# A change to a kernel

A Trainium2 kernel in Tile. Each change is traced through the code before it is run; then its result is given, and at the end why.

## The inputs

From the reference program:

~~~python
D_MODEL = 2048
BATCH = 1
SEQ = 256
DEPTH = 1
CTX_LEN = 256
GRID_W = 64
N_DIR = 2
D_MIX = D_MODEL
SSD_WIDTH = D_MIX // 2
GDN_WIDTH = D_MIX - SSD_WIDTH
SSD_HEAD_DIM = 64
SSD_HEADS = SSD_WIDTH // SSD_HEAD_DIM
SSD_GROUPS = 2
SSD_HEADS_PER_GROUP = SSD_HEADS // SSD_GROUPS
SSD_STATE = 128
SSD_CONV_DIM = SSD_WIDTH + 2 * SSD_GROUPS * SSD_STATE
GDN_HEAD_DIM = 128
GDN_HEADS = GDN_WIDTH // GDN_HEAD_DIM
GDN_CONV_DIM = 3 * GDN_WIDTH
CONV_K = 5
CHUNK = 128
EPS = 1e-6
OFF_XBC = D_MIX
OFF_DT = OFF_XBC + SSD_CONV_DIM
OFF_QKV = OFF_DT + N_DIR * SSD_HEADS
OFF_BETA = OFF_QKV + GDN_CONV_DIM
OFF_ALPHA = OFF_BETA + N_DIR * GDN_HEADS
IN_DIM = OFF_ALPHA + N_DIR * GDN_HEADS
DEPTH_2 = 2
ATTN_WIDTH = D_MODEL // 2
CONV_WIDTH = D_MODEL - ATTN_WIDTH
N_HEADS = 8
HEAD_DV = ATTN_WIDTH // N_HEADS
HEAD_DK = HEAD_DV // 2
N_CONV_GROUPS = 8
CONV_K_2 = 3
D_FF = 4 * D_MODEL
NUM_BUCKETS = 32
MAX_DISTANCE = 128
MAX_EXACT = NUM_BUCKETS // 2
Q_BLOCK = 128
NEG = -1e30
def setup_inputs(seed=0):
    out = dict(first_inputs(seed))
    for name, value in second_inputs(seed + 1).items():
        if name != "x":
            out[name + "_2"] = value
    return out
def setup_inputs(seed=0):
    import zlib
    import numpy as np
    out = dict(_drawn_inputs(seed))
    spreads = {}
    factors = {'conv_ssd_b': 4.064,
     'ssd_d': 2.739,
     'gdn_norm_w': 3.864,
     'q_norm_g_2': 7.083,
     'k_norm_g_2': 5.802,
     'lambda_q1_2': 2.673,
     'subln_g_2': 4.763}
    for name, (base, spread) in spreads.items():
        noise = np.random.default_rng([zlib.crc32(name.encode()), seed]).standard_normal(out[name].shape)
        drawn = base * np.exp(spread * noise) if base else spread * noise
        out[name] = jnp.asarray(drawn.astype(out[name].dtype))
    for name, factor in factors.items():
        out[name] = (out[name] * factor).astype(out[name].dtype)
    return out
~~~

## The kernel

This version passes the check below. Parts that the changes do not touch are left out, as marked.

~~~python
import heapq
import math
from contextlib import ExitStack, nullcontext
import numpy as np
import concourse.bass as bass
import concourse.tile as tile
from concourse import mybir
from concourse._compat import with_exitstack
F32 = mybir.dt.float32
FR = mybir.dt.float32r
I32 = mybir.dt.int32
AF = mybir.ActivationFunctionType
ALU = mybir.AluOpType
AX = mybir.AxisListType
PSUM = bass.MemoryType.PSUM
DRAM = bass.MemoryType.DRAM
D = 2048
T = 256
NK = D // 128
EPS = 1e-6
NEG = -1e30
FFT = 4 * D // 128
CW, HW = 1024, 512
WB, WX = (2, 2), 4
CONSTS = ["ident", "ones", "negf", "negb", "m16f", "m16b", "m32f", "m32b", "bm16"]
class Kern:
    def __init__(self, ctx, tc, a, out, dbg):
        self.ctx, self.tc, self.nc, self.a, self.out, self.dbg = ctx, tc, tc.nc, a, out, dbg or {}
        mk = lambda name, bufs, **kw: ctx.enter_context(tc.tile_pool(name=name, bufs=bufs, **kw))
        self.cp = mk("cp", 1)
        self.xp = mk("xp", 4)
        self.wr, self.wh, self.wl = mk("wr", 3), mk("wh", WB[0] * CW // HW), mk("wl", WB[1] * CW // HW)
        self.s8 = mk("s8", 8)
        self.wx, self.nblk, self.nhalf, self.share = None, 0, 0, SHARE
        self.dp = mk("dp", 2, space=DRAM)
        self.n = 0
    def scope1(self, stack):
        mk = lambda name, bufs, **kw: stack.enter_context(self.tc.tile_pool(name=name, bufs=bufs, **kw))
        self.lp, self.mx = mk("lp", 1), mk("mx", 1)
        self.sm = mk("sm", 2)
        self.pa, self.pb = mk("pa", 2, space=PSUM), mk("pb", 1, space=PSUM)
    def scope2(self, stack):
        mk = lambda name, bufs, **kw: stack.enter_context(self.tc.tile_pool(name=name, bufs=bufs, **kw))
        self.wx, self.c8p, self.s4, self.s2, self.s1 = mk("wx", CW // HW), mk("c8", 2), mk("s4", 11), mk("s2", 8), mk("s1", 6)
        self.sm = mk("sm", 2)
        self.pa, self.pb = mk("pa", 2, space=PSUM), mk("pb", 4, space=PSUM)
    def m(self, shape, tag, dt=F32):
        self.n += 1
        return self.mx.tile(shape, dt, tag=tag, name=f"{tag}_{self.n}", bufs=SLOTS[tag])
    def pt(self, shape, tag):
        self.n += 1
        return self.pb.tile(shape, F32, tag=tag, name=f"p_{tag}_{self.n}", bufs=BANKS[tag])
    def spawn(self, gen, after=0.0):
        self.seq += 1
        heapq.heappush(self.due, (self.now + after, self.seq, gen))
    def drive(self, main):
        self.due, self.seq, self.now = [], 0, 0.0
        self.spawn(main)
        while self.due:
            self.now, _, gen = heapq.heappop(self.due)
            try:
                dt = next(gen)
            except StopIteration:
                continue
            self.spawn(gen, dt)
    def t8(self, shape, dt=F32):
        self.n += 1
        return self.s8.tile(shape, dt, tag="t8", name=f"t8_{self.n}")
    def c8(self):
        self.n += 1
        return self.c8p.tile([128, 2, 4, T], FR, tag="c8", name=f"c8_{self.n}")
    def t4(self, shape, dt=F32):
        self.n += 1
        return self.s4.tile(shape, dt, tag="t4", name=f"t4_{self.n}")
    def t2(self, shape, dt=F32):
        self.n += 1
        return self.s2.tile(shape, dt, tag="t2", name=f"t2_{self.n}")
    def t1(self, shape, dt=F32):
        self.n += 1
        return self.s1.tile(shape, dt, tag="t1", name=f"t1_{self.n}")
    def ts(self, shape, tag, dt=F32, bufs=None):
        self.n += 1
        kw = {} if bufs is None else {"bufs": bufs}
        return self.sm.tile(shape, dt, tag=tag, name=f"{tag}_{self.n}", **kw)
    def ct(self, shape, name, dt=F32):
        return self.cp.tile(shape, dt, tag=name, name=name)
    def lt(self, shape, name, dt=F32):
        return self.lp.tile(shape, dt, tag=name, name=name)
    def xt(self):
        self.n += 1
        return self.xp.tile([128, 4, T], F32, tag="x", name=f"x_{self.n}")
    def acc(self, shape):
        self.n += 1
        return self.pa.tile(shape, F32, tag="acc", name=f"acc_{self.n}")
    def ps(self, shape):
        self.n += 1
        return self.pb.tile(shape, F32, tag="ps", name=f"ps_{self.n}")
    def tap(self, name, ap):
        if name in self.dbg:
            self.nc.sync.dma_start(out=self.dbg[name], in_=ap)
    def tt(self, out, in0, in1, op=ALU.mult, eng=None):
        return (eng or self.nc.vector).tensor_tensor(out=out, in0=in0, in1=in1, op=op)
    def stt(self, out, in0, s, in1, op0, op1, eng=None):
        (eng or self.nc.vector).scalar_tensor_tensor(out=out, in0=in0, scalar=s, in1=in1, op0=op0, op1=op1)
    def tsc(self, out, in0, s1, op0, s2=None, op1=None, eng=None):
        e = eng or self.nc.vector
        if op1 is None:
            e.tensor_scalar(out=out, in0=in0, scalar1=s1, scalar2=None, op0=op0)
        else:
            e.tensor_scalar(out=out, in0=in0, scalar1=s1, scalar2=s2, op0=op0, op1=op1)
    def act(self, out, in_, func=AF.Copy, **kw):
        self.nc.scalar.activation(out=out, in_=in_, func=func, **kw)
    def mm(self, out, lhsT, rhs, start=True, stop=True, skip=False):
        return self.nc.tensor.matmul(out, lhsT, rhs, start=start, stop=stop, skip_group_check=skip)
    def transpose(self, out, in_):
        p = in_.shape[0]
        self.nc.tensor.transpose(out, in_, self.ident[:p, :p])
    def rsqrt(self, out, in_, mul, add, x, t):
        self.tsc(x, in_, mul, ALU.mult, add, ALU.add)
        self.tsc(out.bitcast(I32), x.bitcast(I32), 1, ALU.logical_shift_right)
        self.tsc(out.bitcast(I32), out.bitcast(I32), -1.0, ALU.mult, float(0x5F3759DF), ALU.add)
        for _ in range(3):
            self.tt(t, out, out)
            self.stt(t, t, -0.5, x, ALU.mult, ALU.mult)
            self.stt(out, t, 1.5, out, ALU.add, ALU.mult)
    def split(self, src, hi, lo, eng=None):
        self.act(hi, src)
        self.tt(lo, src, hi.bitcast(F32), ALU.subtract, eng=eng)
    def paced(self, out, in_):
        with self.tc.issue_after(self.last):
            self.nc.sync.dma_start(out=out, in_=in_)
    def block(self, ap, kt):
        self.n += 1
        raw = self.wr.tile([128, CW], F32, tag="raw", name=f"raw_{self.n}")
        self.last = self.nc.sync.dma_start(out=raw, in_=ap).ins
        eng = self.nc.gpsimd if self.share and self.nblk % self.share == self.share - 1 else None
        self.nblk += 1
        his, los = [], []
        for i in range(CW // HW):
            pool = self.wx if self.wx and self.nhalf % WX == 0 else self.wh
            self.nhalf += 1
            hi = pool.tile([128, HW], FR, tag="hi", name=f"hi_{self.n}_{i}")
            lo = self.wl.tile([128, HW], FR, tag="lo", name=f"lo_{self.n}_{i}")
            self.split(raw[:, i * HW:i * HW + HW], hi, lo, eng)
            for o, t in ((his, hi), (los, lo)):
                o += [t[:, j:j + CW // kt] for j in range(0, HW, CW // kt)]
        return his, los
    def proj_steps(self, w, nt, act, N=T, kts=range(NK), ps=None, fine=False):
        ps = self.acc([128, nt, N]) if ps is None else ps
        per_bank = max(1, 512 // N)
        kts = list(kts)
        kt = CW // (nt * 128)
        for k0 in range(0, len(kts), kt):
            hv, lv = self.block(next(w), kt)
            for kk in range(kt):
                i = k0 + kk
                sides = act(kts[i])
                last = i == len(kts) - 1
                for n in range(nt):
                    c = slice(n * 128, n * 128 + 128)
                    o = ps[n][:, 0] if isinstance(ps, list) else ps[:, n]
                    outs = [o[:, s * T:s * T + T] for s in range(len(sides))]
                    for s, (o, (ah, al)) in enumerate(zip(outs, sides)):
                        st = i == 0 and s == 0 and n % per_bank == 0
                        self.mm(o, hv[kk][:, c], ah, start=st, stop=False, skip=True)
                        self.mm(o, hv[kk][:, c], al, start=False, stop=False, skip=True)
                    for o, (ah, al) in zip(outs, sides):
                        self.mm(o, lv[kk][:, c], ah, start=False, stop=last, skip=True)
                if fine:
                    yield
            if not fine:
                yield ps
    def proj(self, *args, **kw):
        for ps in self.proj_steps(*args, **kw):
            pass
        return ps
    def proj_tok(self, w, act):
        ps = self.acc([128, 2, 512])
        kt = CW // 512
        for k0 in range(0, NK, kt):
            hv, lv = self.block(next(w), kt)
            for kk in range(kt):
                k = k0 + kk
                (ah, al), = act(k)
                for c in range(2):
                    s = slice(c * 128, c * 128 + 128)
                    self.mm(ps[:, c, :], ah[:, s], hv[kk], start=(k == 0), stop=False, skip=True)
                    self.mm(ps[:, c, :], al[:, s], hv[kk], start=False, stop=False, skip=True)
                    self.mm(ps[:, c, :], ah[:, s], lv[kk], start=False, stop=(k == NK - 1), skip=True)
        return ps
    def sumsq_add(self, ps, src, first, last):
        n = src.shape[1]
        sq = self.t4([128, 4, T]) if n == 4 else self.m([128, 2, T], "src")
        self.act(sq, src, AF.Square)
        if n == 2 and last:
            for k in range(2):
                i = self.mm(ps, self.ones, sq[:, k, :], start=first and k == 0, stop=k == 1)
            return i
        if n == 4:
            h = self.t2([128, 2, T])
            self.tt(h, sq[:, 0:2, :], sq[:, 2:4, :], ALU.add, eng=self.nc.gpsimd)
        else:
# ... lines 203 to 205 left out
        self.mm(ps, self.ones, f, start=first, stop=last)
    def sumsq_end(self, ps, count, out=None):
        r, x, t = ((self.t1([128, T]) if self.s1 else self.m([128, T], "b16")) for _ in range(3))
        r = out if out is not None else r
        self.rsqrt(r, ps, 1.0 / count, EPS, x, t)
        return r
    def setup(self):
        nc, a = self.nc, self.a
        fv = self.cp.tile([128, a["featv"].shape[1]], F32, tag="featv", name="featv")
        nc.sync.dma_start(out=fv, in_=a["featv"])
        o = 0
        for n, w in FEATV:
            setattr(self, n, fv[:, o:o + w])
            o += w
        self.spent = fv[:, 0:T]
        cs = self.cp.tile([128, 2, 128], F32, tag="consts", name="consts")
        nc.scalar.dma_start(out=cs, in_=a["consts"][:, 0:2, :])
        self.ident, self.ones = cs[:, 0, :], cs[:, 1, :]
    def setup_block1(self):
        nc, a = self.nc, self.a
        cs = self.lt([128, len(CONSTS) - 2, 128], "masks")
        nc.scalar.dma_start(out=cs, in_=a["consts"][:, 2:, :])
        for i, n in enumerate(CONSTS[2:]):
            setattr(self, n, cs[:, i, :])
        rv = self.m([128, a["rowv"].shape[1]], "cX")
        nc.gpsimd.dma_start(out=rv, in_=a["rowv"].rearrange("o w -> (o w)").partition_broadcast(128))
        o = 0
        for n, w in ROWV:
            setattr(self, n, rv[:, o:o + w])
            o += w
    def ada_prepare(self):
        cv = self.cvec.rearrange("p (k t) -> p k t", t=2)
        th = self.lt([128, NK, 2], "cth")
        self.act(th, cv, AF.Tanh, scale=0.5)
        self.stt(th, th, 1.0, cv, ALU.add, ALU.mult)
        self.tsc(th, th, 0.5, ALU.mult)
        st = self.lt([128, NK, 4], "cst", FR)
        self.split(th, st[:, :, 0:2], st[:, :, 2:4])
        self.cst, self.cth, self.nada = st, th, 0
        self.modT = self.lt([128, 48, 2], "modT")
        self.wada = iter([self.a["w_ada"][i] for i in range(96)])
    def ada(self, m0, bank, rings):
        ps = self.pt([4, 512], bank)
# ... lines 249 to 286 left out
        acc = accs[0]
        self.tt(acc, acc, accs[1], ALU.add, eng=self.nc.gpsimd)
# ... lines 289 to 294 left out
    def side_step(self):
        self.nside += 1
        if self.nside > SIDE0:
            self.share = SHZ
            if (self.nside - SIDE0) % SIDE in SIDK:
                next(self.side, None)
    def block1_inputs(self, early, got):
        nc = self.nc
        xs, r = [], []
        def first():
            ps = self.pt([128, 512], "pg")
            for j in range(4):
                if j < 2:
                    t = self.t8([128, 2, 4, T])
                    x = [t[:, 0], t[:, 1]]
                else:
                    x = [self.xt(), self.xt()]
                for s in range(2):
                    nc.sync.dma_start(out=x[s], in_=self.a["xc"][j, s])
                xs.append(x)
                yield
                for k in range(4 * j, 4 * j + 4):
                    sq = self.m([128, 2, T], "src")
                    for s in range(2):
                        self.act(sq[:, s], x[s][:, k % 4, :], AF.Square)
                    self.mm(ps, self.ones, sq.rearrange("p s t -> p (s t)"), start=(k == 0), stop=(k == NK - 1))
                yield
            q, x, t = (self.m([128, 512], "X"), self.m([128, 512], "g"), self.m([128, 512], "g"))
            self.rsqrt(q, ps, 1.0 / D, EPS, x, t)
            r.append(q)
        def along(m0, side):
            for i, dt in enumerate(self.ada(m0, "pc", RINGS)):
                if i % PUMP == 0:
                    next(side, None)
                yield dt
        self.u = [], []
        self.u_lat = self.pick(self.u[1])
        self.u_full = lambda k: self.pick(self.u[0])(k) + self.pick(self.u[1])(k)
        steps = []
        psc = self.lt([128, NK, 2], "psc")
        side = first()
        for j in range(4):
            yield from along(16 + 4 * j, side)
            if not j:
                for _ in side:
                    pass
                for i in range(0, len(early), 2):
                    ps = [self.acc([128, 1, 512]) if t == "acc" else self.pt([128, 1, 512], t) for t in early[i:i + 2]]
                    got += ps
                    steps.append(self.proj_steps(self.win, 2, self.u_full, 512, ps=ps, fine=True))
            m = slice(4 * j, 4 * j + 4)
            self.stt(psc[:, m, :], self.modT[:, 16 + 4 * j:20 + 4 * j, :], 1.0,
                     self.pre_w[:, m].unsqueeze(2).to_broadcast([128, 4, 2]), ALU.add, ALU.mult)
            for s in range(2):
                for k in range(4):
                    x, f = xs[j][s][:, k, :], 4 * j + k
                    self.stt(x, x, psc[:, f, s:s + 1], r[0][:, s * T:s * T + T], ALU.mult, ALU.mult)
            yield from along(4 * j, side)
            for _ in side:
                pass
            for s in range(2):
                u = self.t8([128, 2, 4, T], FR)
                for k in range(4):
                    x, f = xs[j][s][:, k, :], 4 * j + k
                    sh = self.modT[:, f, s:s + 1]
                    self.act(u[:, 0, k, :], x, AF.Identity, bias=sh)
                    self.stt(u[:, 1, k, :], x, sh, u[:, 0, k, :].bitcast(F32), ALU.add, ALU.subtract)
                self.u[s].append(u)
            side = (next(p) for p in steps for _ in range(4))
        for _ in side:
            pass
    @staticmethod
    def pick(pairs):
        return lambda k: [(pairs[k // 4][:, 0, k % 4, :], pairs[k // 4][:, 1, k % 4, :])]
    def small(self, ps):
        nc = self.nc
        fm = self.m([64, 512], "src")
        self.act(fm, ps[0:64, 0, :])
        pt = self.pt([128, 4, 64], "pt")
        for c in range(4):
            self.transpose(pt[:, c, :], fm[:, c * 128:c * 128 + 128])
        B = [128, 4, 64]
        x, e, p, z = (self.m(B, "b16") for _ in range(4))
        self.tt(x, pt, self.dtb.unsqueeze(1).to_broadcast(B), ALU.add)
        self.beta = self.lt([128, 4, 2, 8], "beta")
        bv = pt.rearrange("p c (d w) -> p c d w", d=2)[:, :, :, 24:32]
        self.tsc(self.beta, bv, -1.0, ALU.mult, 80.0, ALU.min)
        self.tsc(e, x, -1.0, ALU.mult)
        self.tt(e, e, x, ALU.min)
        self.act(e, e, AF.Exp)
        self.act(self.beta, self.beta, AF.Exp)
        self.tsc(p, e, 2.0, ALU.add)
        nc.vector.reciprocal(out=p, in_=p)
        self.tt(e, e, p)
        self.tt(z, e, e)
        self.tsc(p, z, 1.0 / 17, ALU.mult)
        for q in (15, 13, 11, 9, 7, 5, 3):
            self.stt(p, p, 1.0 / q, z, ALU.add, ALU.mult)
        self.stt(p, p, 1.0, e, ALU.add, ALU.mult)
        self.tsc(x, x, 0.0, ALU.max)
        self.dt = self.lt(B, "dt")
        self.stt(self.dt, p, 2.0, x, ALU.mult, ALU.add)
        self.tsc(self.beta, self.beta, 1.0, ALU.add)
        nc.vector.reciprocal(out=self.beta, in_=self.beta)
        rate = self.m([128, 64], "b16")
        self.act(rate, self.alog, AF.Exp)
        la = self.m(B, "b16")
        self.stt(la, self.dt, -1.0, rate.unsqueeze(1).to_broadcast(B), ALU.mult, ALU.mult)
        pc = self.pt(B, "pg")
        tri = self.m([128, 2, 128], "aq")
        self.act(tri[:, 0, :], self.negf, AF.Exp)
        self.act(tri[:, 1, :], self.negb, AF.Exp)
        self.mm(pc[:, :, 0:32], tri[:, 0, :], la[:, :, 0:32])
        self.mm(pc[:, :, 32:64], tri[:, 1, :], la[:, :, 32:64])
        self.cum = self.lt(B, "cum")
        self.act(self.cum, pc)
        pe = self.pt(B, "pg")
        self.mm(pe, self.ones, la)
        pr = self.pt([64, 512], "pt")
        for c in range(4):
            self.transpose(pr[:, c * 128:c * 128 + 128], self.cum[:, c, :])
        row = self.m([64, 512], "src")
        self.act(row, pr)
        self.rows = self.dp.tile([64, 512], F32, tag="rows", name="rows", bufs=1)
        nc.gpsimd.dma_start(out=self.rows, in_=row)
        self.dec = self.lt(B, "dec")
        self.act(self.dec, pe, AF.Exp)
        self.dend = self.lt(B, "dend")
        self.tt(self.dend, pe, self.cum, ALU.subtract)
        self.act(self.dend, self.dend, AF.Exp)
        self.eg = self.lt(B, "eg")
        self.act(self.eg, self.cum, AF.Exp)
    def conv_prepare(self):
        self.hw, self.hb = self.convw.rearrange("p (m k) -> p m k", k=5), self.convb
        for v in (self.convw, self.convb):
            self.tsc(v, v, 0.5, ALU.mult)
    def conv(self, ps, m, out, eng=None):
# ... lines 432 to 454 left out
    def tokens(self, src, out):
        pt = self.pt([128, 4, 128], "pt")
        for c in range(4):
            self.transpose(pt[:, c, :], src[:, c * 128:c * 128 + 128])
        self.act(out, pt)
    def sumsq_tok(self, out, src, tag="sqj"):
        j = self.ts([128, 128], tag, bufs=1)
        self.act(j, src, AF.Square, accum_out=out)
# ... lines 463 to 465 left out
        ps = yield from self.full(got)
        self.conv(ps, 8 + h, kT)
        self.tokens(kT, ktok)
        ps = yield from self.full(got)
# ... lines 470 to 472 left out
        for ps in self.proj_steps(self.win, 1, self.u_lat):
# ... lines 474 to 477 left out
    def gdn_head(self, h, kT, ktok, vtok, qT):
# ... lines 479 to 489 left out
        S = [128, 2, 4]
# ... lines 491 to 508 left out
        dnd = self.dp.tile([8, 128], F32, tag="dnd", name=f"dnd{h}")
# ... lines 510 to 516 left out
        AT = []
        dA = self.dp.tile([8, 129, 128], F32, tag="dA", name=f"dA{h}")
        for d in range(2):
# ... lines 520 to 525 left out
            A = self.m([128, 4, 128], "A")
# ... lines 527 to 530 left out
        Q = [64, 16, 16]
# ... lines 532 to 555 left out
        XT = bA
        nc.vector.tensor_copy(out=XT.rearrange("p a b -> p b a"), in_=X)
        dX = self.dp.tile([2, 64, 256], F32, tag="dX", name=f"dX{h}")
# ... lines 559 to 569 left out
        for d in range(2):
            X_, U = self.m(F4, "X"), self.m(F4, "U")
# ... lines 572 to 578 left out
        for l in (16, 32):
            Ws = []
            for d in range(2):
# ... lines 582 to 586 left out
                W = self.m(F4, "W")
# ... lines 588 to 604 left out
        for d in range(2):
            jp, ip = js[d], js[1 - d]
            W = self.m([128, 4, 64], "W64")
# ... lines 608 to 628 left out
        for step in range(4):
            cs = [order[d][step] for d in range(2)]
            R = self.m(P2, "gR")
# ... lines 632 to 654 left out
            V = self.m(P2, "gV")
            self.act(V, pv)
            yield 1.5
            if step < 3:
                pS = self.pt(P2, "pc")
                K = self.m(P2, "gK")
# ... lines 661 to 679 left out
    def gdn_out(self, h, o, rn):
        S = [128, 2]
# ... lines 682 to 696 left out
    def full(self, got):
        if got:
            return got.pop(0)
        ps = None
        for ps in self.proj_steps(self.win, 1, self.u_full, 512):
            yield YF
        return ps
    def ssd_proj(self, g, got=()):
# ... lines 705 to 718 left out
        ps = yield from self.full(got)
# ... lines 720 to 722 left out
        for ps in self.proj_steps(self.win, 1, self.u_lat):
            yield 4.0
        CT = self.m([128, 256], "qT")
        self.conv(ps, 34 + g, CT)
        self.spawn(self.ssd_group(g, xtok, BT, Btok, CT, y), 4.0)
    def ssd_group(self, g, xtok, BT, Btok, CT, y):
# ... lines 729 to 734 left out
        H = [128, 8, 64]
# ... lines 736 to 809 left out
    def gate(self, o):
        for ps in self.proj_steps(self.win, 2, self.u_lat):
            self.zb += 1
            self.side_step()
            yield YZ
        th = self.m([128, 2, T], TH[self.zb // 4 % len(TH)])
        self.act(th, ps, AF.Tanh, scale=0.5)
        self.stt(th, th, 1.0, ps, ALU.add, ALU.mult)
        while o() is None:
            yield 1.0
        self.stt(th, th, 0.5, o(), ALU.mult, ALU.mult)
        return th
    def split_scaled(self, src, scale, hi, lo):
        if scale.shape[1] == 1:
            self.act(hi, src, scale=scale)
            self.stt(lo, src, scale, hi.bitcast(F32), ALU.mult, ALU.subtract)
        else:
            for k in range(src.shape[1]):
                s = scale[:, k:k + 1]
                self.act(hi[:, k, :], src[:, k, :], scale=s)
                self.stt(lo[:, k, :], src[:, k, :], s, hi[:, k, :].bitcast(F32), ALU.mult, ALU.subtract)
    def pair(self):
        return self.t8([128, 2, 4, T], FR)
    def block1(self):
# ... lines 834 to 908 left out
    def early_order(n):
        e = len(EARLY) // 2
        return [4 * p + j for j in range(4) for p in range(e)] + list(range(4 * e, n))
    def residual(self, j, last):
        x, xl = self.x[j], self.xl[j]
        for k in range(4):
            with self.tc.issue_after(last) if last else nullcontext():
                f = 4 * j + k
                self.stt(x[:, k, :], x[:, k, :], self.gp[:, f:f + 1], self.rpost, ALU.mult, ALU.mult)
            last = self.tt(x[:, k, :], x[:, k, :], xl[:, k, :], ALU.add).ins
            yield k, last
    def norm_in(self, g, first=False):
        ss = self.ps([128, T])
        a, last = [], None
        for j in range(4):
            p = self.pair()
            x, gj = self.x[j], g[:, 4 * j:4 * j + 4]
            if first:
                for k, last in self.residual(j, last):
                    self.split_scaled(x[:, k:k + 1, :], gj[:, k:k + 1], p[:, 0, k:k + 1], p[:, 1, k:k + 1])
                self.tap(f"h{j}", x)
            else:
                self.split_scaled(x, gj, p[:, 0], p[:, 1])
            a.append(p)
        for j in range(4):
            self.sumsq_add(ss, self.x[j], j == 0, j == 3)
        r = self.sumsq_end(ss, D)
        return self.pick(a), r
    def bias_prepare(self):
# ... lines 938 to 947 left out
        line = self.dp.tile([16, 384], F32, tag="line", name="line", bufs=1)
# ... lines 949 to 955 left out
    def bias_tables(self, last):
        self.bias = self.dp.tile([8, 128, 512], F32, tag="bias", name="bias", bufs=1)
        for h, b in enumerate(self.rows_b):
            p = self.pt([128, 512], "pgpc"[h // 2 % 2 * 2:][:2])
            with self.tc.issue_after(last):
                last = self.mm(p, self.flip, b.rearrange("p m k -> p (m k)")).ins
            o = self.m([128, 512], "AU"[h % 2])
            self.act(o, p)
            self.nc.sync.dma_start(out=self.bias[h], in_=o)
    def layer(self, l):
        nc, a = self.nc, self.a
        lam_init = 0.8 - 0.6 * math.exp(-0.3 * l)
        B = [128, 4, 256]
        act, r = self.norm_in(self.attn_g[:, 16 * l:16 * l + 16], l == 0)
        rb = r.unsqueeze(1).to_broadcast(B)
        w = iter([a["w_in_2"][l, i] for i in range(a["w_in_2"].shape[1])])
        lv = self.t1([128, 2, 2, 64])
        nc.gpsimd.dma_start(out=lv.rearrange("p m u w -> p (m u w)"), in_=a["lamv"][l].partition_broadcast(128))
        lt = self.t1([128, 2, 64])
        self.tt(lt, lv[:, :, 0, :], lv[:, :, 1, :])
        ls = self.ts([128, 2], "lams", bufs=1)
        nc.vector.tensor_reduce(out=ls, in_=lt, axis=AX.X, op=ALU.add)
        self.act(ls, ls, AF.Exp)
        nlam = self.ts([128, 1], "nlam", bufs=2)
        self.stt(nlam, ls[:, 1:2], -lam_init, ls[:, 0:1], ALU.add, ALU.subtract)
        sel = self.t4([128, 2, 512])
        nc.scalar.dma_start(out=sel.rearrange("p a b -> p (a b)"), in_=a["selk"])
        sl2 = self.t2([128, 512])
        nc.scalar.dma_start(out=sl2, in_=a["sel2"])
        pn = self.ps([32, 256])
        qk = []
        for u in range(4):
            ps = self.proj(w, 4, act)
            t = self.t4(B)
            self.tt(t, ps, rb)
            qk.append(t)
            sq = self.t4(B)
            self.act(sq, t, AF.Square)
            for i in range(4):
                m = 4 * u + i
                self.mm(pn, sl2[:, 32 * m:32 * m + 32], sq[:, i, :], start=(m == 0), stop=(m == 15))
# ... lines 997 to 1005 left out
        self.stt(gqk, self.qg[:, l:l + 1], 64.0 ** -0.5, self.kg[:, l:l + 1], ALU.mult, ALU.mult)
        kz = [[self.t4(B) for _ in range(2)] for _ in range(2)]
        for g in range(2):
            for m in range(2):
# ... lines 1010 to 1022 left out
        cat, oas = [None] * 4, []
        sg = self.ts([128, 1], "sg", bufs=2)
        self.tsc(sg, self.subln_g[:, l:l + 1], 1.0 - lam_init, ALU.mult)
        def heads():
            for h in range(8):
                if h % 4 == 0:
                    oas.append(self.t4([128, 2, 4, 128]))
                oa = oas[h // 4]
                bias = self.t2([128, 2, 256])
                nc.gpsimd.dma_start(out=bias.rearrange("p m k -> p (m k)"), in_=self.bias[h])
                pT = self.t2([128, 3, 128])
                pt = self.ps([128, 3, 128])
                pps = [self.ps([128, 384]) for m in range(2)]
                for m in range(2):
                    for b in range(2):
                        self.mm(pps[m][:, 128 * b:384 * b + 128 * (1 - b)], qk[h // 4][:, h % 4, b * 128:b * 128 + 128],
                                kz[h // 4][m][:, h % 4, 0:128 * (b + 1)])
                for b in range(2):
                    nk = 128 * (b + 1)
                    s = self.t2([128, 2, nk])
                    for m in range(2):
                        self.stt(s[:, m, :], pps[m][:, 128 * b:128 * b + nk], rqk[:, b, 2 * h + m:2 * h + m + 1],
                                 bias[:, m, 256 - nk:256], ALU.mult, ALU.add)
                    mx = self.ts([128, 2], "mx")
                    nc.vector.tensor_reduce(out=mx, in_=s, axis=AX.X, op=ALU.max, negate=True)
                    sm = self.ts([128, 2], "smx")
                    for m in range(2):
                        self.act(s[:, m, :], s[:, m, :], AF.Exp, bias=mx[:, m:m + 1], accum_out=sm[:, m:m + 1])
                    nc.vector.reciprocal(out=sm, in_=sm)
                    self.tt(sm[:, 1:2], sm[:, 1:2], nlam)
                    p = self.t1([128, nk])
                    self.act(p, s[:, 0, :], scale=sm[:, 0:1])
                    self.stt(p, s[:, 1, :], sm[:, 1:2], p, ALU.mult, ALU.add)
                    for kc in range(b + 1):
                        self.transpose(pt[:, b + kc, :], p[:, kc * 128:kc * 128 + 128])
                self.act(pT, pt)
                po = self.ps([128, 2, 128])
                hv = slice(h * 128, h * 128 + 128)
                self.mm(po[:, 0, :], pT[:, 0, :], v[:, 0, hv])
                self.mm(po[:, 1, :], pT[:, 1, :], v[:, 0, hv], stop=False)
                self.mm(po[:, 1, :], pT[:, 2, :], v[:, 1, hv], start=False)
                for b in range(2):
                    self.act(oa[:, b, h % 4, :], po[:, b, :], AF.Square, accum_out=ssv[:, b, h:h + 1])
                nc.vector.tensor_copy(out=oa[:, :, h % 4, :], in_=po)
                if h % 4 == 3:
                    g = h // 4
                    S = [128, 2, 4]
                    ro, x, t = (self.ts(S, f"ro{i}", bufs=1) for i in range(3))
                    self.rsqrt(ro, ssv[:, :, 4 * g:4 * g + 4], 1.0 / 128, EPS, x, t)
                    pair = self.t8([128, 2, 4, 256], FR)
                    for b in range(2):
                        ov = oa[:, b]
                        self.tt(ov, ov, ro[:, b].unsqueeze(2).to_broadcast([128, 4, 128]))
                        pt = self.ps([128, 4, 128])
                        for i in range(4):
                            self.transpose(pt[:, i, :], oa[:, b, i, :])
                        c = slice(b * 128, b * 128 + 128)
                        self.act(pair[:, 0, :, c], pt, scale=sg)
                        self.stt(pair[:, 1, :, c], pt, sg, pair[:, 0, :, c].bitcast(F32), ALU.mult, ALU.subtract)
                    cat[g] = pair
                yield
        def convs():
            for g in range(2):
                for ps in self.proj_steps(w, 4, act):
                    yield
                gc = self.t4(B)
                self.tt(gc, ps, rb)
                self.tt(gc, gc, rb)
                for ps in self.proj_steps(w, 4, act):
                    yield
                self.tt(gc, gc, ps)
                cv = self.t4(B)
                cw = self.conv2.rearrange("p (l m k) -> p l m k", l=2, k=3)
                for i in range(4):
                    wk = cw[:, l, 4 * g + i, :]
                    self.act(cv[:, i, :], gc[:, i, :], scale=wk[:, 2:3])
                    for k in (0, 1):
                        o = 2 - k
                        self.stt(cv[:, i, o:256], gc[:, i, 0:256 - o], wk[:, k:k + 1], cv[:, i, o:256], ALU.mult, ALU.add)
                self.tt(cv, cv, rb)
                for ps in self.proj_steps(w, 4, act):
                    yield
                self.tt(cv, cv, ps)
                pair = self.c8()
                self.split(cv, pair[:, 0], pair[:, 1])
                cat[2 + g] = pair
        hd, at = heads(), list(HEADS)
        for i, _ in enumerate(convs()):
            while at and at[0] <= i:
                next(hd)
                at.pop(0)
        w = iter([a["w_out_2"][l, i] for i in range(a["w_out_2"].shape[1])])
        cact = self.pick(cat)
        for j in range(4):
            ps = self.proj(w, 4, cact)
            self.tt(self.x[j], self.x[j], ps, ALU.add)
            self.tap(f"a{l}{j}", self.x[j])
        act, r = self.norm_in(self.mlp_g[:, 16 * l:16 * l + 16])
        rb = r.unsqueeze(1).to_broadcast(B)
        wu = iter([a["w_up_2"][l, i] for i in range(a["w_up_2"].shape[1])])
        wd = iter([a["w_down_2"][l, i] for i in range(a["w_down_2"].shape[1])])
        G = 8
        hs = {}
        def up(g):
            hs[g] = []
            for u in range(2):
                ps = self.proj(wu, 4, act)
                t = self.t4(B)
                self.stt(t, ps, 0.0, rb, ALU.max, ALU.mult)
                self.act(t, t, AF.Square)
                pair = self.t8([128, 2, 4, 256], FR) if u else self.c8()
                self.split(t, pair[:, 0], pair[:, 1])
                hs[g].append(pair)
        def down(g):
            h = hs.pop(g)
            hact = self.pick(h)
            for j in range(4):
                ps = self.proj(wd, 4, hact, kts=range(8))
                self.tt(self.x[j], self.x[j], ps, ALU.add)
        up(0)
        for g in range(1, G):
            up(g)
            down(g - 1)
        down(G - 1)
    def tokr(self, r, c):
        if id(r) not in self.rtok:
            p = self.ps([128, 2])
            for i in range(2):
                self.mm(p[:, i:i + 1], r[0:1, i * 128:i * 128 + 128], self.ones[0:1, 0:1])
            t = self.ts([128, 2], "rtok", bufs=2)
            self.act(t, p)
            self.rtok[id(r)] = (r, t)
        return self.rtok[id(r)][1][:, c:c + 1]
# ... lines 1156 to 1168 left out
SLOTS = {"src": 2, "cc": 2, "kT": 3, "vT": 1, "tok": 6, "g": 2, "A": 4, "X": 2, "U": 4, "Am": 2, "W": 2,
         "qT": 3, "aq": 6, "b16": 4, "W64": 1, "cX": 2, "gR": 1, "gV": 1, "gK": 1, "gS": 2, "hs": 2}
BANKS = {"pt": 1, "pA": 1, "pg": 2, "pc": 2}
PUMP = 3
TH = ("hs",)
GO = "pA"
YO, YP = 1.0, 15.0
COPY = ("W", "W", "Am")
EARLY = ("acc", "acc", "pA", "pg")
POOL = (8, (1, 4, 6))
SHARE = 4
RINGS = (("tok", "tok", "kT", "tok", "Am"), ("A", "A", "hs"), ("U", "U", "W"))
SIDE0, SIDE, SIDK = 0, 2, (0,)
HEADS = range(0, 40, 5)
SHZ = 4
LATE = (2, 0)
BTAG = ("tok",) * 5 + ("kT",) * 3
RINGZ = ("W", "Am")
GT = ("vT", "g")
YF, YL, YZ = 6.0, 4.0, 5.0
FEATV = [("cvec", 32), ("b_ada", 48), ("pre_w", 16), ("post_w", 16), ("convw", 180), ("convb", 12), ("ssd_nw", 8),
         ("gdn_nw", 1), ("attn_g", 32), ("mlp_g", 32), ("qg", 2), ("kg", 2), ("subln_g", 2), ("conv2", 48),
         ("dskip", 8)]
ROWV = [("dtb", 64), ("alog", 64)]
@with_exitstack
def kernel_body(ctx: ExitStack, tc: tile.TileContext, a, out, dbg=None):
    Kern(ctx, tc, a, out, dbg).run()
def _feat(v):
    return v.reshape(-1, 128).T
def _blocks(w, units):
    out = []
    for cols in units:
        kt = CW // len(cols)
        sub = w[:, cols]
        k = sub.shape[0] // (128 * kt)
        out.append(sub.reshape(k, kt, 128, len(cols)).transpose(0, 2, 1, 3).reshape(k, 128, CW))
    return np.concatenate(out, 0)
# ... lines 1206 to 1219 left out
    return np.stack([c[n] for n in CONSTS], 1)
def _onehot():
    n = 255 - np.arange(256)
    nf = np.maximum(n, 16).astype(np.float32)
    large = 16 + (np.log(nf / np.float32(16)) / np.float32(math.log(128 / 16)) * np.float32(16)).astype(np.int32)
    b = np.where(n < 16, n, np.minimum(large, 31))
    return (b[None, :] == np.arange(32)[:, None]).astype(np.float32)
def _pack(i):
# ... lines 1228 to 1231 left out
    p["xc"] = x.reshape(4, 4, 128, 2, T).transpose(0, 3, 2, 1, 4)
    tiles = lambda o, n: np.arange(o, o + 128 * n)
    order = [16, 0, 20, 4, 24, 8, 28, 12, 32, 36, 40, 44]
    p["w_ada"] = _blocks(g["w_ada"][0], [tiles(128 * m, 4) for m in order])
    qkv, dt, be, al, xbc = 3616, 3584, 6688, 6704, 2048
    sm = []
    for d in range(2):
        sm += [np.arange(dt + 16 * d, dt + 16 * d + 16), np.arange(al + 8 * d, al + 8 * d + 8),
               np.arange(be + 8 * d, be + 8 * d + 8)]
    sm = np.concatenate(sm)
    units = [np.concatenate([sm, sm])]
    for s in range(2):
        units += [tiles(xbc + 512 * s + 128 * m, 1) for m in range(4)]
        units += [tiles(xbc + 1024 + 128 * s, 1), tiles(xbc + 1280 + 128 * s, 1)]
    for h in range(8):
        units += [tiles(qkv + 1024 + 128 * h, 1), tiles(qkv + 2048 + 128 * h, 1), tiles(qkv + 128 * h, 1)]
    e = len(EARLY)
    units = [np.concatenate(units[i:i + 2]) for i in range(0, e, 2)] + units[e:]
    units += [tiles(o, 2) for o in range(0, 2048, 256)]
    p["w_in"] = _blocks(g["w_in"][0], units)
    p["w_out"] = _blocks(g["w_out"][0], [tiles(256 * j, 2) for j in range(8)])
    u2 = [tiles(512 * j, 4) for j in (0, 1, 2, 3, 4, 5, 8, 10, 6, 9, 11, 7)]
    p["w_in_2"] = np.stack([_blocks(w, u2) for w in g["w_in_2"]])
    p["w_out_2"] = np.stack([_blocks(w, [tiles(512 * j, 4) for j in range(4)]) for w in g["w_out_2"]])
    p["w_up_2"] = np.stack([_blocks(w, [tiles(512 * j, 4) for j in range(16)]) for w in g["w_up_2"]])
    p["w_down_2"] = np.stack([np.concatenate([_blocks(w[1024 * s:1024 * s + 1024], [tiles(512 * j, 4) for j in range(4)])
                                              for s in range(8)]) for w in g["w_down_2"]])
    cv = np.stack([g["c_ctx"], g["c"][0]], 1).reshape(16, 128, 2).transpose(1, 0, 2).reshape(128, 32)
    taps = np.concatenate([g["conv_gdn_w"][0], g["conv_ssd_w"][0]], 1)
    taps = taps.reshape(5, 36, 128).transpose(2, 1, 0).reshape(128, 180)
    c2 = g["conv_w_2"].reshape(2, 3, 8, 128).transpose(3, 0, 2, 1).reshape(128, 48)
    two = lambda v: np.concatenate([v, v], 1).T
    fv = {"cvec": cv, "b_ada": _feat(g["b_ada"][0]), "pre_w": _feat(g["pre_norm_w"][0]),
          "post_w": _feat(g["post_norm_w"][0]), "convw": taps, "convb": _feat(g["conv_ssd_b"][0]),
          "ssd_nw": _feat(g["ssd_norm_w"][0]), "gdn_nw": _feat(g["gdn_norm_w"][0]),
          "attn_g": _feat(g["attn_norm_g_2"].reshape(-1)), "mlp_g": _feat(g["mlp_norm_g_2"].reshape(-1)),
          "qg": two(g["q_norm_g_2"]), "kg": two(g["k_norm_g_2"]), "subln_g": _feat(g["subln_g_2"].reshape(-1)),
          "conv2": c2, "dskip": _feat(np.repeat(g["ssd_d"][0], 64))}
    p["featv"] = np.concatenate([fv[n] for n, _ in FEATV], 1)
    z8 = np.zeros(8, f)
    rowd = lambda s, d: np.concatenate([np.concatenate([s[0, k], d[0, k], z8]) for k in range(2)])
    lam = np.stack([np.stack([g["lambda_q1_2"], g["lambda_k1_2"]], 1), np.stack([g["lambda_q2_2"], g["lambda_k2_2"]], 1)], 1)
    rv = {"dtb": rowd(g["ssd_dt_bias"], g["gdn_dt_bias"]), "alog": rowd(g["ssd_a_log"], g["gdn_a_log"])}
    p["rowv"] = np.concatenate([rv[n] for n, _ in ROWV])[None]
    sk = np.zeros((128, 8, 128), f)
    s2 = np.zeros((128, 16, 32), f)
# ... lines 1278 to 1287 left out
def kernel(**inputs):
    import concourse.bacc as _bacc
    from concourse.bass_utils import run_bass_kernel_spmd as _run
    nc = _bacc.Bacc("TRN2", target_bir_lowering=False, num_devices=1)
    arrays = _pack(inputs)
    aps = {n: nc.dram_tensor(n, v.shape, mybir.dt.from_np(v.dtype), kind="ExternalInput").ap() for n, v in arrays.items()}
    out = nc.dram_tensor("out", (4, 128, 4, 256), F32, kind="ExternalOutput").ap()
    with tile.TileContext(nc, schedule_with_timeline_sim=True) as tc:
        kernel_body(tc, aps, out)
    r = _run(nc, [arrays], core_ids=[0])
    o = r.results[0]["out"]
    return o.transpose(0, 2, 1, 3).reshape(D, T).T.reshape(1, T, D)
~~~

## The check

Each version is built for the chip and then run in the instruction-level simulator with its race detector on. The run must end, and the outputs must be finite and agree with the reference within bounds. A version can fail by a data race, a semaphore race, a deadlock, NaN or inf, wrong values, a read of memory that it has not written, or a refusal by the build. The simulator fills memory that was never written with NaN and refuses most reads of bytes that still belong to an earlier tile. Tile gives a tile its slot at its first write; tiles of one tag take their slots in the order in which the code first writes them, while other ready work may be reordered; a deadlock over slots is found when the kernel is built.

## Change 1, to the kernel above

~~~diff
--- before.py
+++ after.py
@@ -147,7 +147,7 @@
         return his, los
     def proj_steps(self, w, nt, act, N=T, kts=range(NK), ps=None, fine=False):
         ps = self.acc([128, nt, N]) if ps is None else ps
-        per_bank = max(1, 512 // N)
+        per_bank = 1 if isinstance(ps, list) or len(ps.shape) == 4 else max(1, 512 // N)
         kts = list(kts)
         kt = CW // (nt * 128)
         for k0 in range(0, len(kts), kt):
@@ -159,21 +159,36 @@
                 for n in range(nt):
                     c = slice(n * 128, n * 128 + 128)
                     o = ps[n][:, 0] if isinstance(ps, list) else ps[:, n]
-                    outs = [o[:, s * T:s * T + T] for s in range(len(sides))]
-                    for s, (o, (ah, al)) in enumerate(zip(outs, sides)):
-                        st = i == 0 and s == 0 and n % per_bank == 0
-                        self.mm(o, hv[kk][:, c], ah, start=st, stop=False, skip=True)
-                        self.mm(o, hv[kk][:, c], al, start=False, stop=False, skip=True)
-                    for o, (ah, al) in zip(outs, sides):
-                        self.mm(o, lv[kk][:, c], ah, start=False, stop=last, skip=True)
+                    self.product(o, hv[kk][:, c], lv[kk][:, c], sides, i == 0 and n % per_bank == 0, last)
                 if fine:
                     yield
             if not fine:
                 yield ps
+    def product(self, o, hw, lw, sides, first, last):
+        if len(o.shape) == 3:
+            self.mm(o.rearrange("p a t -> p (a t)"), hw, sides, start=first, stop=False, skip=True)
+            self.mm(o[:, 1, :], lw, sides[:, 0, :], start=False, stop=last, skip=True)
+            return
+        ah, al = sides if isinstance(sides, tuple) else (sides[:, 0, :], sides[:, 1, :])
+        self.mm(o, hw, ah, start=first, stop=False, skip=True)
+        self.mm(o, hw, al, start=False, stop=False, skip=True)
+        self.mm(o, lw, ah, start=False, stop=last, skip=True)
     def proj(self, *args, **kw):
         for ps in self.proj_steps(*args, **kw):
             pass
         return ps
+    def two_steps(self, w, act, kts=range(NK)):
+        return self.proj_steps(w, 2, act, kts=kts, ps=self.acc([128, 2, 2, T]))
+    def two(self, *args, **kw):
+        for ps in self.two_steps(*args, **kw):
+            pass
+        return ps
+    def sum2(self, out, ps):
+        self.act(out, ps[:, :, 0, :])
+        self.tt(out, out, ps[:, :, 1, :], ALU.add)
+    def add2(self, x, ps):
+        for i in range(2):
+            self.tt(x, x, ps[:, :, i, :], ALU.add)
     def proj_tok(self, w, act):
         ps = self.acc([128, 2, 512])
         kt = CW // 512
@@ -181,7 +196,7 @@
             hv, lv = self.block(next(w), kt)
             for kk in range(kt):
                 k = k0 + kk
-                (ah, al), = act(k)
+                ah, al = act(k)[:, 0, :], act(k)[:, 1, :]
                 for c in range(2):
                     s = slice(c * 128, c * 128 + 128)
                     self.mm(ps[:, c, :], ah[:, s], hv[kk], start=(k == 0), stop=False, skip=True)
@@ -327,9 +342,9 @@
                 if i % PUMP == 0:
                     next(side, None)
                 yield dt
-        self.u = [], []
-        self.u_lat = self.pick(self.u[1])
-        self.u_full = lambda k: self.pick(self.u[0])(k) + self.pick(self.u[1])(k)
+        self.u = []
+        self.u_lat = lambda k: self.u[k // 2][:, :, k % 2, 1, :]
+        self.u_full = lambda k: tuple(self.u[k // 2][:, i, k % 2].rearrange("p s t -> p (s t)") for i in range(2))
         steps = []
         psc = self.lt([128, NK, 2], "psc")
         side = first()
@@ -352,20 +367,21 @@
             yield from along(4 * j, side)
             for _ in side:
                 pass
-            for s in range(2):
-                u = self.t8([128, 2, 4, T], FR)
-                for k in range(4):
-                    x, f = xs[j][s][:, k, :], 4 * j + k
-                    sh = self.modT[:, f, s:s + 1]
-                    self.act(u[:, 0, k, :], x, AF.Identity, bias=sh)
-                    self.stt(u[:, 1, k, :], x, sh, u[:, 0, k, :].bitcast(F32), ALU.add, ALU.subtract)
-                self.u[s].append(u)
+            for h in range(2):
+                u = self.t8([128, 2, 2, 2, T], FR)
+                for k in range(2):
+                    for s in range(2):
+                        x, f = xs[j][s][:, 2 * h + k, :], 4 * j + 2 * h + k
+                        sh = self.modT[:, f, s:s + 1]
+                        self.act(u[:, 0, k, s, :], x, AF.Identity, bias=sh)
+                        self.stt(u[:, 1, k, s, :], x, sh, u[:, 0, k, s, :].bitcast(F32), ALU.add, ALU.subtract)
+                self.u.append(u)
             side = (next(p) for p in steps for _ in range(4))
         for _ in side:
             pass
     @staticmethod
     def pick(pairs):
-        return lambda k: [(pairs[k // 4][:, 0, k % 4, :], pairs[k // 4][:, 1, k % 4, :])]
+        return lambda k: pairs[k // 4][:, :, k % 4, :]
     def small(self, ps):
         nc = self.nc
         fm = self.m([64, 512], "src")
@@ -985,9 +1001,10 @@
         pn = self.ps([32, 256])
         qk = []
         for u in range(4):
-            ps = self.proj(w, 4, act)
             t = self.t4(B)
-            self.tt(t, ps, rb)
+            for i in range(2):
+                self.sum2(t[:, 2 * i:2 * i + 2], self.two(w, act))
+            self.tt(t, t, rb)
             qk.append(t)
             sq = self.t4(B)
             self.act(sq, t, AF.Square)
@@ -1082,30 +1099,37 @@
                     cat[g] = pair
                 yield
         def convs():
-            for g in range(2):
-                for ps in self.proj_steps(w, 4, act):
+            cw = self.conv2.rearrange("p (l m k) -> p l m k", l=2, k=3)
+            B2 = [128, 2, 256]
+            r2 = r.unsqueeze(1).to_broadcast(B2)
+            for g in range(4):
+                if g % 2 == 0:
+                    cat[2 + g // 2] = pair = self.c8()
+                gc, p = self.t2(B2), self.t2(B2)
+                for ps in self.two_steps(w, act):
                     yield
-                gc = self.t4(B)
-                self.tt(gc, ps, rb)
-                self.tt(gc, gc, rb)
-                for ps in self.proj_steps(w, 4, act):
+                self.sum2(gc, ps)
+                self.tt(gc, gc, r2)
+                self.tt(gc, gc, r2)
+                for ps in self.two_steps(w, act):
                     yield
-                self.tt(gc, gc, ps)
-                cv = self.t4(B)
-                cw = self.conv2.rearrange("p (l m k) -> p l m k", l=2, k=3)
-                for i in range(4):
-                    wk = cw[:, l, 4 * g + i, :]
+                self.sum2(p, ps)
+                self.tt(gc, gc, p)
+                cv = self.t2(B2)
+                for i in range(2):
+                    wk = cw[:, l, 2 * g + i, :]
                     self.act(cv[:, i, :], gc[:, i, :], scale=wk[:, 2:3])
                     for k in (0, 1):
                         o = 2 - k
                         self.stt(cv[:, i, o:256], gc[:, i, 0:256 - o], wk[:, k:k + 1], cv[:, i, o:256], ALU.mult, ALU.add)
-                self.tt(cv, cv, rb)
-                for ps in self.proj_steps(w, 4, act):
+                self.tt(cv, cv, r2)
+                for ps in self.two_steps(w, act):
                     yield
-                self.tt(cv, cv, ps)
-                pair = self.c8()
-                self.split(cv, pair[:, 0], pair[:, 1])
-                cat[2 + g] = pair
+                p = self.t2(B2)
+                self.sum2(p, ps)
+                self.tt(cv, cv, p)
+                h = slice(2 * (g % 2), 2 * (g % 2) + 2)
+                self.split(cv, pair[:, 0, h], pair[:, 1, h])
         hd, at = heads(), list(HEADS)
         for i, _ in enumerate(convs()):
             while at and at[0] <= i:
@@ -1114,8 +1138,8 @@
         w = iter([a["w_out_2"][l, i] for i in range(a["w_out_2"].shape[1])])
         cact = self.pick(cat)
         for j in range(4):
-            ps = self.proj(w, 4, cact)
-            self.tt(self.x[j], self.x[j], ps, ALU.add)
+            for i in range(2):
+                self.add2(self.x[j][:, 2 * i:2 * i + 2], self.two(w, cact))
             self.tap(f"a{l}{j}", self.x[j])
         act, r = self.norm_in(self.mlp_g[:, 16 * l:16 * l + 16])
         rb = r.unsqueeze(1).to_broadcast(B)
@@ -1126,9 +1150,10 @@
         def up(g):
             hs[g] = []
             for u in range(2):
-                ps = self.proj(wu, 4, act)
                 t = self.t4(B)
-                self.stt(t, ps, 0.0, rb, ALU.max, ALU.mult)
+                for i in range(2):
+                    self.sum2(t[:, 2 * i:2 * i + 2], self.two(wu, act))
+                self.stt(t, t, 0.0, rb, ALU.max, ALU.mult)
                 self.act(t, t, AF.Square)
                 pair = self.t8([128, 2, 4, 256], FR) if u else self.c8()
                 self.split(t, pair[:, 0], pair[:, 1])
@@ -1137,8 +1162,8 @@
             h = hs.pop(g)
             hact = self.pick(h)
             for j in range(4):
-                ps = self.proj(wd, 4, hact, kts=range(8))
-                self.tt(self.x[j], self.x[j], ps, ALU.add)
+                for i in range(2):
+                    self.add2(self.x[j][:, 2 * i:2 * i + 2], self.two(wd, hact, kts=range(8)))
         up(0)
         for g in range(1, G):
             up(g)
@@ -1250,11 +1275,12 @@
     units += [tiles(o, 2) for o in range(0, 2048, 256)]
     p["w_in"] = _blocks(g["w_in"][0], units)
     p["w_out"] = _blocks(g["w_out"][0], [tiles(256 * j, 2) for j in range(8)])
-    u2 = [tiles(512 * j, 4) for j in (0, 1, 2, 3, 4, 5, 8, 10, 6, 9, 11, 7)]
+    u2 = [tiles(256 * j, 2) for j in range(8)] + [tiles(512 * j, 4) for j in (4, 5)]
+    u2 += [tiles(o + 256 * j, 2) for j in range(4) for o in (4096, 5120, 3072)]
     p["w_in_2"] = np.stack([_blocks(w, u2) for w in g["w_in_2"]])
-    p["w_out_2"] = np.stack([_blocks(w, [tiles(512 * j, 4) for j in range(4)]) for w in g["w_out_2"]])
-    p["w_up_2"] = np.stack([_blocks(w, [tiles(512 * j, 4) for j in range(16)]) for w in g["w_up_2"]])
-    p["w_down_2"] = np.stack([np.concatenate([_blocks(w[1024 * s:1024 * s + 1024], [tiles(512 * j, 4) for j in range(4)])
+    p["w_out_2"] = np.stack([_blocks(w, [tiles(256 * j, 2) for j in range(8)]) for w in g["w_out_2"]])
+    p["w_up_2"] = np.stack([_blocks(w, [tiles(256 * j, 2) for j in range(32)]) for w in g["w_up_2"]])
+    p["w_down_2"] = np.stack([np.concatenate([_blocks(w[1024 * s:1024 * s + 1024], [tiles(256 * j, 2) for j in range(8)])
                                               for s in range(8)]) for w in g["w_down_2"]])
     cv = np.stack([g["c_ctx"], g["c"][0]], 1).reshape(16, 128, 2).transpose(1, 0, 2).reshape(128, 32)
     taps = np.concatenate([g["conv_gdn_w"][0], g["conv_ssd_w"][0]], 1)
~~~

### Trace

1. Inventory, in diff order.
 - `per_bank` becomes 1 for a list `ps` or a 4-D `ps`.
 - `product` replaces the inner matmul loops. It has a 3-D branch with two matmuls and a 2-D branch with three.
 - `two_steps`, `two`, `sum2` and `add2` are new. They use an "acc" tile of [128,2,2,256].
 - `proj_tok` indexes `act(k)`, now a 3-D access pattern.
 - `self.u` becomes one list of [128,2,2,2,T] tiles, and `u_lat`, `u_full` and `pick` change their return form.
 - In `layer`, q/k, convs, w_out, up and down use pairs of 128-row outputs. The convs' `gc` and `cv` move from tag "t4" to "t2", and `c8` is requested at even `g`.
 - `_pack` reorders four weights into 256-wide units, except v's two 512-wide units.

2. PSUM size and banks. [128,2,2,256] fp32 is 4096 bytes per partition, which is two 2 KiB banks, as [128,4,256] was. With two slots plus `pb` at four the sum stays at eight banks. For n=0, `ps[:, 0]` is [128,2,256], exactly bank 0 of the tile; n=1 is bank 1. Does each bank get its own clear? `len(ps.shape) == 4` gives `per_bank = 1`, so `first` is true at i=0 for n=0 and for n=1. The first matmul covers all 512 columns, so it overwrites the whole bank and sets every bit. Closed.

3. Arithmetic of the 3-D branch. `sides` is `pairs[k // 4][:, :, k % 4, :]`, [128,2,256], with hi at 0 and lo at 1. `self.mm(o.rearrange("p a t -> p (a t)"), hw, sides, ...)` puts hw·ah in columns 0–255 and hw·al in 256–511. The next matmul adds lw·ah to `o[:, 1, :]`. Adding halves 0 and 1 gives the same three products as before. Trip i=0 overwrites and then adds; i=8 adds; i=15 adds and stops. Order on TensorE: the PSUM page of the Trainium skill says matmul writes land in issue order.

4. Does half 0 suffer because no matmul with `stop=True` covers it? The wide one always has `stop=False`. The PSUM page of the Trainium skill says the last-matmul flag has no observable effect, and every call passes `skip=True`, which goes to `skip_group_check`. The bytes are written and complete before the read, which Tile orders. A builder check on this is not visible.

5. Operand legality. The moving operand is 512 elements, at the 512 limit, with two runs of 256 at a fixed stride along the free dimension; partition stays dim 0. Output is 512 fp32 in one bank. Ranks differ (2-D output, 3-D rhs) while counts match, 2·256 = 512. Dtypes are FR on both sides. Nothing printed refuses this; it remains a small build risk.

6. The 2-D branch.
 - `u_lat(k)` is `u[k//2][:, :, k%2, 1, :]`, [128,2,256]; `ps[:, n]` is [128,256], so the branch takes `sides[:, 0, :]` and `sides[:, 1, :]`.
 - In `gate`, N=256 gives `per_bank = 2`, so n=1 does not clear n=0's bits in the shared bank.
 - `u_full` returns a tuple, `rearrange("p s t -> p (s t)")` merges adjacent dims to 512, and `o` is [128,512]. s=0 occupies columns 0–255, as before.

7. Are the `u` tiles there before `u_full` reads them? After j=0 the list holds two tiles, covering k=0..3. The next `side` makes four `next(p)` per early generator, and with kt=4 and `fine` these are k=0..3, reading `u[0]` and `u[1]`. At j=3 the list has eight tiles and k=15 reads `u[7]`. Every [i,k,s] plane is written by the `act` and `stt` pair. The shift index is f=4j+2h+k, from 0 to 15, matching k//2 = 2j+h.

8. "t8" slots. The new tile is 2·2·2·256·4 = 8192 bytes, equal to the old. At most eight are needed: two x tiles plus two u tiles after j=0, and the x tiles are done by j=1. The h=1 tile of j still needs x of j, so j=0 has four live. No circular wait.

9. Weight order. `_blocks` with 256 columns gives kt=4 and 2048/512 = 4 blocks. q/k: 8 units × 4 = 32, consumed as u·2+i, columns 512u+256i. v: two units × 8 = 16, matching the two 512-wide units. Convs: 12 × 4 = 48 in order 4096, 5120, 3072 plus 256j, matching the old 8, 10, 6 and 9, 11, 7. The total is 96, as before. w_out is 8×4. up is 32×4, with unit 4g+2u+i. down is 1024/512 = 2 blocks per unit, and `kts=range(8)` with kt=4 consumes two. In `block`, each half of 512 yields two 256-wide views, four in all.

10. `convs` index and count. Four g × three projections × four yields is 48; the old was 2×3×8 = 48, so all eight heads at 0,5,…,35 run. `wk` uses 2g+i, from 0 to 7. `gc` is first·r²·second, then the taps, then r and third, as before. The c8 pair is split into halves h=0:2 and 2:4, so g=0,1 fill `cat[2]` and g=2,3 fill `cat[3]`. `act`, `w` and `r` are rebound only after the convs loop is finished.

11. Could "t2" with eight slots deadlock? A tile is [128,2,256], 2 KiB, equal to the existing maximum. In code order, `gc` may span a head; the head needs bias, pT and two `s`, five live in all. `cv` may span another, again five, with `p` short-lived. Eight suffices, and no held tile's last use awaits a ninth. "t4" demand falls: gc and cv leave it, q/k keep one `t` and its partner per `u`, and up its one `t`.

12. Evacuation. `sum2` reads half 0 on ScalarE, then VectorE adds half 1 with one PSUM input and `out` in SBUF. The dependency through `out` keeps the two engines off the bank at once. `add2` is two VectorE adds in order. ReLU in `up` runs after the full sum: `self.stt(t, t, 0.0, rb, ALU.max, ALU.mult)`. r is positive, so this matches. `proj_tok` takes two 2-D slices.

13. Left-out lines: `block1`, `gdn_proj`, `ssd_proj` and `run` are partly unseen. If one builds its own list of pairs, `product` would not take it. That is not decided here.

14. Weighing. No fault was found in banks, indices, slots or weight order. The riskiest new access is the 512-wide matmul into the 4-D accumulator, closed by `per_bank = 1` with `i == 0 and n % per_bank == 0`. The residual risks are a builder check on the rank mismatch or on the unstopped half, and unseen callers of `pick`. The forecast is a pass.

Verdict before the run: it passes the check (chance of passing: 84 in 100).

### Result

The version deadlocked.

~~~text
DeadlockException: Deadlock detected!
Tile t8_1513_8169 (needed by I-8171, InstActivation from kernel.py::112) is waiting for a slot of tag 't8' of pool 's8' (bufs=8); all of that tag's slots are held by t8_134_490, t8_135_499, t8_240_861, t8_241_870, t8_346_1232, t8_347_1241, t8_452_1603, t8_453_1612.
Tile hs_1571_8509 (needed by I-8510, InstActivation from kernel.py::112) is waiting for a slot of tag 'hs' of pool 'mx' (bufs=2); all of that tag's slots are held by hs_1473_7856, hs_1508_8146.
Tile hi_1638_0_8937 (needed by I-8939, InstActivation from kernel.py::112) is waiting for a slot of tag 'hi' of pool 'wh' (bufs=4); all of that tag's slots are held by hi_1624_0_8832, hi_1624_1_8836, hi_1633_0_8895, hi_1633_1_8899.
Tile acc_1623_8829 (needed by I-8840, InstMatmult from kernel.py::114) is waiting for a slot of tag 'acc' of pool 'pa' (bufs=2); all of that tag's slots are held by acc_1515_8181, acc_1574_8518.
Tile raw_1646_9056 (needed by I-9057, InstDMACopy from kernel.py::135) is waiting for a slot of tag 'raw' of pool 'wr' (bufs=3); all of that tag's slots are held by raw_1638_8935, raw_1639_8969, raw_1645_9022.
If the tiles on a line above must be live at the same time, raise bufs= for their tag or give some of them another tag.
  line 1321, in kernel: with tile.TileContext(nc, schedule_with_timeline_sim=True) as tc:
~~~

## Trying a fix

The message gives all eight "t8" slots to `t8_134`/`135`, `240`/`241`, `346`/`347` and `452`/`453`: two tiles per `j`, the `u` tiles. Step 8 counted slots only while `u` is built. Change 1 made each tile hold both streams, `[128, 2, 2, 2, T]`; `u_lat` reads all eight, so none frees until `gate` has issued its last projection. Before, the four tiles of `self.u[0]` freed after the last `u_full`. `t8_1513`, written by an activation, is likely a `pair()` of left-out `block1`: `hs` results wait on it, then `acc`, `hi` and `raw`. This repair gives context and latent separate tiles, so `u_full` needs one product per stream. More `bufs` would cost SBUF; the wide `layer` products can stay.

~~~diff
--- before.py
+++ after.py
@@ -170,5 +170,9 @@
             self.mm(o[:, 1, :], lw, sides[:, 0, :], start=False, stop=last, skip=True)
             return
-        ah, al = sides if isinstance(sides, tuple) else (sides[:, 0, :], sides[:, 1, :])
+        if isinstance(sides, tuple):
+            for s, side in enumerate(sides):
+                self.product(o[:, s * T:s * T + T], hw, lw, side, first and s == 0, last)
+            return
+        ah, al = sides[:, 0, :], sides[:, 1, :]
         self.mm(o, hw, ah, start=first, stop=False, skip=True)
         self.mm(o, hw, al, start=False, stop=False, skip=True)
@@ -343,7 +347,7 @@
                     next(side, None)
                 yield dt
-        self.u = []
-        self.u_lat = lambda k: self.u[k // 2][:, :, k % 2, 1, :]
-        self.u_full = lambda k: tuple(self.u[k // 2][:, i, k % 2].rearrange("p s t -> p (s t)") for i in range(2))
+        self.u = [], []
+        self.u_lat = self.pick(self.u[1])
+        self.u_full = lambda k: (self.pick(self.u[0])(k), self.pick(self.u[1])(k))
         steps = []
         psc = self.lt([128, NK, 2], "psc")
@@ -368,13 +372,12 @@
             for _ in side:
                 pass
-            for h in range(2):
-                u = self.t8([128, 2, 2, 2, T], FR)
-                for k in range(2):
-                    for s in range(2):
-                        x, f = xs[j][s][:, 2 * h + k, :], 4 * j + 2 * h + k
-                        sh = self.modT[:, f, s:s + 1]
-                        self.act(u[:, 0, k, s, :], x, AF.Identity, bias=sh)
-                        self.stt(u[:, 1, k, s, :], x, sh, u[:, 0, k, s, :].bitcast(F32), ALU.add, ALU.subtract)
-                self.u.append(u)
+            for s in range(2):
+                u = self.t8([128, 2, 4, T], FR)
+                for k in range(4):
+                    x, f = xs[j][s][:, k, :], 4 * j + k
+                    sh = self.modT[:, f, s:s + 1]
+                    self.act(u[:, 0, k, :], x, AF.Identity, bias=sh)
+                    self.stt(u[:, 1, k, :], x, sh, u[:, 0, k, :].bitcast(F32), ALU.add, ALU.subtract)
+                self.u[s].append(u)
             side = (next(p) for p in steps for _ in range(4))
         for _ in side:
~~~

The four context tiles free again after the last `u_full`, so gate outputs can take "t8" slots while `u_lat` keeps only four. In the stream loop only the first matmul of `s == 0` clears the bank; the second stream then overwrites its own columns. Sizes and "t8" counts are those of the passing kernel. The remaining risk is a second fault in `layer` that the deadlock hid: "t2" needs at most seven by recount, and half 0 is never stopped. A pass is likely. Chance of passing: 85 in 100.

The patched version passed the check.

The run confirms that the deadlock is gone and that no second fault appears in `layer`; the patched version was not run on a chip. It does not test the three hunks separately. The patch cures the fault. Separate tiles were one repair and not the only one: the message also offers more `bufs` or another tag, and neither was tried. The patch gives up the 512-wide products of `u_full`: six matmuls of 256 columns now replace three of 512. That a left-out `pair()` writes `t8_1513` stays a guess, marked likely.

## Why change 1 failed

The deciding rule is that a slot returns to its tag only after the last use of the whole tile, and a further tile of the tag waits while every slot is held. It comes from Tile's slot allocation. Before the change the streams lay in separate tiles, so the context tiles ended with `u_full` and left four slots, though `gate` went on reading the latent ones.

On a chip. The build stops while the instructions are being ordered, so no program exists and nothing reaches a chip.

The trace in hindsight. Step 8 failed. It compared bytes, "8192 bytes, equal to the old", counted live tiles only inside `block1_inputs`, and ended "No circular wait". It did not ask which read is the last of each `u` tile.

The printed code gave most of the answer, all but the use of `gate`'s results, which lies in left-out lines: `u_lat` with `k // 2` reaches indices 0 to 7, `s8` has eight buffers, `pair` draws from the same tag, and `gate` still reads `u_lat`. `SLOTS` gives `hs` only two slots, so the gates cannot run ahead to finish.

Step 6 checked the shape of the `u_lat` slice but not which tiles it keeps alive. Step 14's "No fault was found in banks, indices, slots or weight order" therefore rested on an incomplete slot count. The rank mismatch and the unstopped half, which it named as residual risks, are both still in the patched version, which passed, so neither was a fault in this check.

To carry over. When a change regroups data among tiles of one tag, list the last reader of each tile before and after. Equal bytes and tile counts do not help if data that die early now share tiles with data read until the end, while later tiles of that tag need the slots.
